# Two transformer layers with mixed attention, convolution and gated FFN

A Trainium2 kernel in Tile, and a series of changes to it. Each change is traced through the code, then its result is given.

Each layer runs a head of four projections, several attention branches with a convolution, an output projection and a gated feed-forward whose column blocks 5 to 20 use a seven-product block scheme. A recording pass first lists every weight unit in `order`. The building pass then loads units on SP into `raw` or `g` tiles, and ScalarE and VectorE split each into a rounded part and a remainder (`whi`, `wlo` or `g` tiles) for TensorE. The sums that the seven products need are built in DRAM tiles by copies on SP and accumulating DMAs on Pool, issued in steps while other work runs. Tile inserts the waits between engines and gives out slots tag by tag in code order, while `MANUAL`, `in_order` and `ffn_order` fix the order of chosen engines.

## The inputs

The reference program's inputs, by name, type and shape:

~~~text
x: float32 [1, 512, 1024]
norm_mix_pre: float32 [2, 1024]
norm_mix_post: float32 [2, 1024]
norm_ffn_pre: float32 [2, 1024]
norm_ffn_post: float32 [2, 1024]
w_in: float32 [2, 1024, 3608]
nsa_cmp_pos: float32 [2, 2, 32, 64]
nsa_cmp_w1: float32 [2, 2, 2048, 256]
nsa_cmp_w2: float32 [2, 2, 256, 64]
swa_sinks: float32 [2, 8]
conv_w: float32 [2, 31, 512]
conv_b: float32 [2, 512]
conv_ln_g: float32 [2, 512]
conv_ln_b: float32 [2, 512]
pool_w: float32 [2, 4, 128, 128]
pool_scale: float32 [2, 512]
w_branch: float32 [2, 4, 512, 1024]
w_gate: float32 [2, 1024, 4096]
w_o: float32 [2, 1024, 1024]
ffn_w_up: float32 [2, 1024, 5632]
ffn_conv_w: float32 [2, 3, 5632]
ffn_conv_b: float32 [2, 5632]
ffn_w_down: float32 [2, 2816, 1024]
~~~

## The kernel

This version passes the check below. Parts that the changes do not touch are left out, as marked.

~~~python
from collections import deque
from contextlib import ExitStack
import numpy as np
import concourse.bass as bass
import concourse.tile as tile
from concourse import mybir
F32 = mybir.dt.float32
F32R = mybir.dt.float32r
AF = mybir.ActivationFunctionType
ALU = mybir.AluOpType
AX = mybir.AxisListType
PSUM = bass.MemoryType.PSUM
DRAM = bass.MemoryType.DRAM
L = 2
D = 1024
S = 512
DFF = 2816
NP_ = DFF // 128
EPS = 1e-6
BIG = 1e30
C_GELU = 0.7978845608028654
O_AKV = 512
O_AG = 1280
O_DQ = 1304
O_DKV = 1816
O_B = 2072
O_C = 3096
WMAX = 1024
def place(k):
    return 16 if k[0] == "fs" else 0
def unit_width(k):
    if k[0] == "fs":
        return (1024, 1024, 0, 0)[k[2]]
    return {"vt": 816, "w2": 640, "pw": 512, "up": 512}.get(k[0], 1024)
P_CW, P_CB, P_LG, P_LB, P_PS, P_FW, P_FB, P_POS, P_SK = 0, 124, 128, 132, 136, 140, 272, 316, 348
NPRM = 356
C_COS, C_SIN, C_CM, C_DM, C_CMP, C_RM, C_PT, C_BD, C_ID = 0, 512, 1024, 1536, 1792, 1920, 1924, 1988, 1992
NCST = 2120
NG = 60
NRAW = 5
NSPL = 4
MANUAL = {mybir.EngineType.SP, mybir.EngineType.Pool}
LT = 3
SCA = 2
SCD = 3
F_C = 2.5
F_T = 2.8
F_V = 1.6
Y_X = 2.0
Y_G = 6.0
Y_R = 3.0
Y_K = 6.0
T_R = 1.0
T_K = 3.0
T_A = 5.5
T_Q = 3.0
T_C = 5.0
W_LO = 0.22
SLACK = 0.9
SLACK0 = 0.6
SLACK2 = 1.5
MAXB = 1.5
SEVEN = set(range(5, NP_ - 1))
EVERY = 13.5
FROM = 80.0
H_2 = 1.0
H_T = 3.0
class Null:
    def __getattr__(self, n):
        return self
    def __call__(self, *a, **k):
        return self
    def __getitem__(self, i):
        return self
    def __enter__(self):
        return self
    def __exit__(self, *a):
        return False
def build(tc, x, wts, prm, gains, cst, out, order=None):
    nc = tc.nc
    recording = order is None
    order = [] if recording else order
    V, A, G, T, SP = nc.vector, nc.scalar, nc.gpsimd, nc.tensor, nc.sync
    with ExitStack() as ctx:
        pool = lambda name, bufs, **k: ctx.enter_context(tc.tile_pool(name=name, bufs=bufs, **k))
        pc = pool("cst", 1)
        pw = pool("w", 1)
        pg = pool("g", 1)
# ... lines 89 to 91 left out
        uid = [0]
        def nm(s):
            uid[0] += 1
            return f"{s}{uid[0]}"
        def slot(w=512, dt=F32, name="g"):
            return pg.tile([128, w], dt, tag="g", bufs=NG, name=nm(name))
        def small(w=8, name="sm"):
            return pg.tile([128, w], F32, tag="sm", bufs=32, name=nm(name))
        def bank(name="ps"):
            return ps_.tile([128, 512], F32, tag="ps", bufs=8, name=nm(name))
        def f(t):
            return t.bitcast(F32)
        def dram(src, offset, ap):
            return src if recording else bass.AP(tensor=src.tensor, offset=src.offset + offset, ap=ap)
        offs = []
        o = 0
        for _, k in order:
            offs.append(o)
            o += 128 * unit_width(k)
        pos = {"dma": 0, "spl": 0, "use": 0}
        raw, parts = {}, {}
        def w_early(i):
            if recording:
                return
            raw[i] = [slot(name="br") for _ in range(2)]
            for h in range(2):
                SP.dma_start(raw[i][h], dram(wts, offs[i] + h * 512, [[1024, 128], [1, 512]]))
        def w_dma():
            while pos["dma"] < len(order) and sum(not isinstance(r, list) for r in raw.values()) < NRAW:
                i = pos["dma"]
                w = unit_width(order[i][1])
                key = order[i][1]
                blk = lambda j, c: dram(wts, offs[j] + c, [[1024, 128], [1, 512]])
                if key[0] == "fs" and key[2]:
                    t = sums[order[i][0], key[1]]
                    if key[2] == 3:
                        raw[i] = [slot(name="rs")]
                        SP.dma_start(raw[i][0], t[:, 1536:2048])
                    else:
                        raw[i] = pw.tile([128, WMAX], F32, tag="raw", bufs=NRAW, name=nm("raw"))
                        if key[2] == 1:
                            SP.dma_start(raw[i], t[:, 0:1024])
                        else:
                            SP.dma_start(raw[i][:, 0:512], t[:, 1024:1536])
                            SP.dma_start(raw[i][:, 512:1024], blk(order.index((order[i][0], ("fs", key[1], 1))), 512))
                elif i not in raw and w:
                    raw[i] = pw.tile([128, WMAX], F32, tag="raw", bufs=NRAW, name=nm("raw"))
                    SP.dma_start(raw[i][:, :w], dram(wts, offs[i], [[w, 128], [1, w]]))
                pos["dma"] += 1
        sums, presum = {}, deque()
        def sum_up(l):
            if recording:
                return
            steps = {}
            for i, (ll, key) in enumerate(order):
                if ll != l or key[0] != "fs" or key[2]:
                    continue
                n = len([k for k in sums if k[0] == l])
                t = sums[l, key[1]] = pd.tile([128, 2048], F32, name=nm("sum"))
                b = lambda j, c, w=512: dram(wts, offs[j] + c, [[1024, 128], [1, w]])
                s2, s1, s3, s4 = (t[:, c:c + 512] for c in (0, 512, 1024, 1536))
                def copies(i=i, t=t, b=b, s1=s1, s2=s2):
                    SP.dma_start(s1, b(i + 1, 0))
                    SP.dma_start(s2, b(i, 0))
                    SP.dma_start(t[:, 1024:2048], b(i, 0, 1024))
                def one(i=i, b=b, s1=s1, s3=s3):
                    G.dma_start(s1, b(i + 1, 512), accum_op=ALU.add)
                    G.dma_start(s3, b(i + 1, 0), accum_op=ALU.add)
                def two(s1=s1, s2=s2):
                    G.dma_start(s2, s1, accum_op=ALU.add)
                def three(s2=s2, s4=s4):
                    G.dma_start(s4, s2, accum_op=ALU.add)
                for k, fn in ((0, copies), (5, one), (7, two), (9, three)):
                    steps.setdefault(n + k, []).append(fn)
            presum.extend(steps[k] for k in sorted(steps))
            credit_p[0] = -FROM
        credit_p = [0.0]
        def presums(us):
            credit_p[0] += us
            while presum and credit_p[0] >= EVERY:
                credit_p[0] -= EVERY
                for fn in presum.popleft():
                    fn()
        def split_tiles(i):
            ts = [pw.tile([128, WMAX + 128], F32R, tag=t, bufs=NSPL, name=nm(t)) for t in ("whi", "wlo")]
            return [t[:, place(order[i][1]):] for t in ts]
        def halves(i, *srcs):
            hi, lo = split_tiles(i)
            c = 0
            for s, n in srcs:
                A.activation(hi[:, c:c + n], s, AF.Copy)
                V.tensor_tensor(lo[:, c:c + n], s, f(hi[:, c:c + n]), op=ALU.subtract)
                c += n
            parts[i] = (hi, lo)
        def w_seven(i):
            r = raw.pop(i)
            halves(i, (r[0], 512) if isinstance(r, list) else (r, 1024))
        def w_split(q, roomy=False):
            if recording:
                return
            while pos["spl"] <= min(q, len(order) - 1):
                i = pos["spl"]
                w_dma()
                w = unit_width(order[i][1])
                if order[i][1][0] == "fs":
                    w_seven(i)
                    pos["spl"] += 1
                    w_dma()
                    continue
                r = raw.pop(i)
                if roomy:
                    hs, ls = [], []
                    for c in range(0, w, 512):
                        n = min(512, w - c)
                        hi, lo = slot(dt=F32R, name="bh"), slot(dt=F32R, name="bl")
                        src = r[c // 512] if isinstance(r, list) else r[:, c:c + n]
                        A.activation(hi[:, :n], src, AF.Copy)
                        V.tensor_tensor(lo[:, :n], src, f(hi[:, :n]), op=ALU.subtract)
                        hs.append(hi)
                        ls.append(lo)
                    parts[i] = (hs, ls)
                else:
                    hi, lo = split_tiles(i)
                    for c, s in ((0, r[0]), (512, r[1])) if isinstance(r, list) else ((0, r[:, :w]),):
                        n = 512 if isinstance(r, list) else w
                        A.activation(hi[:, c:c + n], s, AF.Copy)
                        V.tensor_tensor(lo[:, c:c + n], s, f(hi[:, c:c + n]), op=ALU.subtract)
                    parts[i] = (hi, lo)
                pos["spl"] += 1
                w_dma()
        def w_ahead(n=NSPL - 1):
            w_split(pos["use"] - 1 + n)
        def w_get(l, key):
            if recording:
                order.append((l, key))
                return nc, nc
            assert order[pos["use"]] == (l, key), (order[pos["use"]], key)
            w_split(pos["use"])
            p = parts.pop(pos["use"])
            pos["use"] += 1
            return p
        def wc(w, c, n=128):
            if isinstance(w, list):
                return w[c // 512][:, c % 512:c % 512 + n]
            return w[:, c:c + n]
        bg = deque()
        clk = {"pe": 0.0, "dve": 0.0, "slack": SLACK}
        def pe(us):
            clk["pe"] += us
        def dve(us):
            clk["dve"] = max(clk["dve"], clk["pe"]) + us
        def behind():
            return clk["dve"] - clk["pe"]
        due = []
        def later(us, fn):
            due.append([us, fn])
            due.sort(key=lambda e: e[0])
        def flush():
            while due:
                due.pop(0)[1]()
        def pump(us):
            for e in due:
                e[0] -= us
            while due and due[0][0] <= 0.0:
                due.pop(0)[1]()
            pe(us)
            presums(us)
            dve(W_LO * us)
            while bg and behind() < clk["slack"]:
                bg.popleft()()
        MM = 0.2133
        def mm(o, lhsT, rhs, start, stop, **kw):
            T.matmul(o, lhsT=lhsT, rhs=rhs, start=start, stop=stop, **kw)
        def t_group(ps, l, key, hi, lo):
            w, wl = w_get(l, key)
            n = len(hi)
            for kt in range(n):
                c = kt * 128
# ... lines 270 to 272 left out
                if kt == n // 2:
                    w_ahead()
                if kt % 2 == 1:
                    pump(6 * MM)
                    yield 6 * MM
        def proj(ps, l, key):
            return t_group(ps, l, key, [hT_hi[:, k, :] for k in range(8)], [hT_lo[:, k, :] for k in range(8)])
        def run(g):
            for _ in g:
                pass
        def hilo(src, scale=1.0, name="hl"):
            dve(0.62)
            hi = slot(dt=F32R, name=name + "h")
            lo = slot(dt=F32R, name=name + "l")
            if scale == 1.0:
                A.activation(hi, src, AF.Copy)
                V.tensor_tensor(lo, src, f(hi), op=ALU.subtract)
            else:
                A.activation(hi, src, AF.Copy, scale=scale)
                V.scalar_tensor_tensor(lo, src, scale, f(hi), op0=ALU.mult, op1=ALU.subtract)
            return hi, lo
        def load_gain(l, j):
            r = []
            for h in range(2):
                g = slot(name="gain")
                SP.dma_start(g, dram(gains, (l * 4 + j) * D + h * 512, [[0, 128], [1, 512]]))
                r.append(g)
            return r
        def load_x(src, t):
            hs = []
            for h in range(2):
                s = slot(name="xr")
                SP.dma_start(s, src[t * 128:(t + 1) * 128, h * 512:(h + 1) * 512])
                hs.append(s)
            return hs
        def rstd(a0, a1):
            v = small()
            V.tensor_scalar(v[:, 0:1], a0, EPS, a1, op0=ALU.add, op1=ALU.add)
            G.tensor_tensor(v[:, 1:2], v[:, 0:1], mhalf[:, 0:1], op=ALU.pow)
            return v[:, 1:2]
        def sumsq(src):
            j = slot(name="junk")
            a = small()
            A.activation(j, src, AF.Square, scale=1.0 / 32.0, accum_out=a[:, 0:1])
            return a[:, 0:1]
        class PreNorm:
            def __init__(self, gain):
                self.gain, self.sq, self.r, self.y = gain, {}, {}, {}
            def square(self, t, xs):
                self.sq[t] = (xs, [sumsq(xs[h]) for h in range(2)])
            def root(self, t):
                self.r[t] = rstd(*self.sq[t][1])
            def scale(self, t):
                xs = self.sq.pop(t)[0]
                self.y[t] = []
                for h in range(2):
                    o = slot(name="yn")
                    V.scalar_tensor_tensor(o, xs[h], self.r[t], self.gain[h], op0=ALU.mult, op1=ALU.mult)
                    self.y[t].append(o)
            def turn(self, *ts):
                bs = {}
                for t in ts:
                    y = self.y.pop(t)
                    for h in range(2):
                        bs[t, h] = bank("tr")
                        for k in range(4):
                            T.transpose(bs[t, h][:, k * 128:k * 128 + 128], y[h][:, k * 128:k * 128 + 128], ident)
                        bv = bs[t, h].rearrange("p (k t) -> p k t", k=4)
                        A.activation(hT_hi[:, h * 4:h * 4 + 4, t * 128:t * 128 + 128], bv, AF.Copy)
                for h in range(2):
                    for t in ts:
                        r = slice(h * 4, h * 4 + 4), slice(t * 128, t * 128 + 128)
                        bv = bs[t, h].rearrange("p (k t) -> p k t", k=4)
                        V.tensor_tensor(hT_lo[:, r[0], r[1]], bv, f(hT_hi[:, r[0], r[1]]), op=ALU.subtract)
        region = ExitStack()
        ffn_order = ExitStack()
        def in_order(*engines):
            region.enter_context(tc.manual_schedule(engines=set(engines)))
        E_A, E_V, E_T = mybir.EngineType.Activation, mybir.EngineType.DVE, mybir.EngineType.PE
        def head(l, keys, hooks):
            ws = [w_get(l, k) for k in keys]
            banks = [bank("hd") for _ in keys]
            for p in range(2):
                q = slice(p * 256, p * 256 + 256)
                for m, (w, wl) in enumerate(ws):
                    for kt in range(8):
                        c = kt * 128
                        mm(banks[m][:, q], wc(w, c), hT_hi[:, kt, q], kt == 0, False)
                        mm(banks[m][:, q], wc(wl, c), hT_hi[:, kt, q], False, False)
                    for kt in range(8):
                        mm(banks[m][:, q], wc(w, kt * 128), hT_lo[:, kt, q], False, kt == 7)
                        if kt == 0:
                            hooks.get(p * len(keys) + m + 0.5, lambda: None)()
                    hooks.get(p * len(keys) + m + 1.0, lambda: None)()
                    if p == 1 or m >= 2:
                        w_ahead()
            region.close()
            return banks
        def split_act(act, n):
            for kt in sorted(act)[:n]:
                if isinstance(act[kt][1], float):
                    act[kt] = hilo(act[kt][0], scale=act[kt][1], name="f")
        def boundary(l, name, act, nu, gp, gn, xsrc, store):
            last = gn is None
            TAIL = 4
            gpost = load_gain(l, gp)
            pre, yg, xn, r = {}, {}, {}, {}
            def one(hf, t, u, w, wl, k):
                kt = 2 * u + k
                hi, lo = act[kt]
                c = k * 512
                q = slice(t * 128, t * 128 + 128)
                mm(banks[t], hi[:, q], wc(w, c, 512), kt == 0, False)
                mm(banks[t], hi[:, q], wc(wl, c, 512), False, False)
                mm(banks[t], lo[:, q], wc(w, c, 512), False, kt == 2 * nu - 1)
            def w_tail():
                q = pos["use"] + TAIL - 1
                w_split(q - 1)
                w_split(q if last else q + 1, True)
            banks = [bank("tk") for _ in range(4)]
            for u in range(nu):
                split_act(act, 2 * u + 8)
                w, wl = w_get(l, (name, 0, u))
                if u < nu - 1:
                    for k in range(2):
                        for t in range(4):
                            one(0, t, u, w, wl, k)
                        if k == 0:
                            w_ahead()
                else:
                    for t in range(4):
                        for k in range(2):
                            one(0, t, u, w, wl, k)
                        if t == 1:
                            w_ahead()
                            if nu == TAIL:
                                w_tail()
                        a = sumsq(banks[t])
                        o = slot(name="yg")
                        V.tensor_tensor(o, banks[t], gpost[0], op=ALU.mult)
                        pre[t] = (o, a)
            xres = {t: load_x(xsrc, t) for t in range(2)}
            pn = None if last else PreNorm(load_gain(*gn))
            banks = [bank("tk") for _ in range(4)]
            for u in range(nu - TAIL):
                w, wl = w_get(l, (name, 1, u))
                for k in range(2):
                    for t in range(4):
                        one(1, t, u, w, wl, k)
                    if k == 0:
                        w_ahead()
                        if u == nu - TAIL - 1:
                            w_tail()
            tail = [(u, w_get(l, (name, 1, u))) for u in range(nu - TAIL, nu)]
            ffn_order.close()
            if not last:
                in_order(E_A, E_V, E_T)
                w_split(pos["use"] + 3, True)
            def a(t):
                s = sumsq(banks[t])
                o = slot(name="yg")
                V.tensor_tensor(o, banks[t], gpost[1], op=ALU.mult)
                yg[t] = (pre[t][0], o)
                r[t] = rstd(pre[t][1], s)
            def b(t):
                xn[t] = []
                for h in range(2):
                    o = slot(name="xn")
                    V.scalar_tensor_tensor(o, yg[t][h], r[t], xres[t][h], op0=ALU.mult, op1=ALU.add)
                    SP.dma_start(store[t * 128:(t + 1) * 128, h * 512:(h + 1) * 512], o)
                    xn[t].append(o)
                if t < 2:
                    xres[t + 2] = load_x(xsrc, t + 2)
                if not last:
                    pn.square(t, xn.pop(t))
            def some(t, units):
                for u, (w, wl) in units:
                    for k in range(2):
                        one(1, t, u, w, wl, k)
            for t in range(4):
                some(t, tail[:TAIL // 2])
# ... lines 454 to 466 left out
            pn.scale(3)
            return {H_2: lambda: pn.turn(2), H_T: lambda: pn.turn(3)}
        ident = pc.tile([128, 128], F32, name="ident")
        cs = pc.tile([128, NCST - 128], F32, name="cs")
# ... lines 471 to 478 left out
        mhalf = pc.tile([128, 16], F32, name="mhalf")
        G.memset(mhalf, -0.5)
        prm_tile = lambda: pc.tile([128, NPRM + 8], F32, tag="prm", bufs=1, name=nm("prm"))
        pr = prm_tile()
        hT_hi = pc.tile([128, 8, 512], F32R, name="hT_hi")
        hT_lo = pc.tile([128, 8, 512], F32R, name="hT_lo")
        scr = {}
        for l in range(L):
            scr[l, 0] = pd.tile([S, D], F32, name=f"scr{l}a")
            if l < L - 1:
                scr[l, 1] = pd.tile([S, D], F32, name=f"scr{l}b")
        def load_prm(l, t):
            SP.dma_start(t[:, :NPRM], prm[l])
            return t
        def rope(pa, pb, r, scale=1.0):
            a = slot(name="ra")
            b = slot(name="rb")
            A.activation(a, pa, AF.Copy, scale=scale)
            A.activation(b, pb, AF.Copy, scale=scale)
            r1, t1, r2, t2 = (slot(name="rt") for _ in range(4))
            dve(3.7)
            V.tensor_tensor(r1, a, cos, op=ALU.mult)
            V.tensor_tensor(t1, b, sin, op=ALU.mult)
            V.tensor_tensor(r2, b, cos, op=ALU.mult)
            V.tensor_tensor(t2, a, sin, op=ALU.mult)
            V.tensor_tensor(r1, r1, t1, op=ALU.subtract)
            V.tensor_tensor(r2, r2, t2, op=ALU.add)
            later(T_R, lambda: r.extend((hilo(r1), hilo(r2))))
            return a, b
        def stack(dst, row, src, srow):
            G.dma_start(f(dst[row:row + 32, :]), f(src[srow:srow + 32, :]))
        def stack_q(r1, r2, h):
            q = slot(dt=F32R, name="Q")
            for i, s in enumerate((r1[0], r2[0], r1[1], r2[1])):
                stack(q, 32 * i, s, 32 * h)
            return q
        def stack_k(r1, r2, p):
            ks = []
            for part in range(2):
                k = slot(dt=F32R, name="K")
                for i in range(2):
                    stack(k, 64 * i, r1[part], p)
                    stack(k, 64 * i + 32, r2[part], p)
                ks.append(k)
            return ks
        hooks = {}
        for l in range(L):
# ... lines 526 to 530 left out
            if l == 0:
                xs = [load_x(x, 0), load_x(x, 1)]
                gain = load_gain(0, 0)
                SP.dma_start(ident, cst[:, C_ID:])
                w_early(0)
                w_early(1)
                xs.append(load_x(x, 2))
                w_early(2)
                xs.append(load_x(x, 3))
                w_early(3)
                load_prm(0, pr)
                SP.dma_start(cs, cst[:, :C_ID])
                pn = PreNorm(gain)
                for t in range(2):
                    pn.square(t, xs[t])
                    pn.root(t)
                for t in range(2):
                    pn.scale(t)
                w_split(0, True)
                pn.turn(0, 1)
                w_split(1, True)
                pn.square(2, xs[2])
                pn.root(2)
                w_split(2, True)
                pn.scale(2)
                pn.square(3, xs[3])
                pn.root(3)
                w_split(3, True)
                pn.scale(3)
                hooks = {1.5: (lambda: pn.turn(2)), 2.5: (lambda: pn.turn(3))}
                xs = None
            nsink = small(name="nsink")
            V.tensor_scalar(nsink, pr[:, P_SK:P_SK + 8], -1.0, None, op0=ALU.mult)
            ka, kb, kcb, vcb = head(l, [("KA",), ("KB",), ("kc",), ("vc",)], hooks)
            hooks = {}
            sum_up(l)
            if not recording:
                for i, k in enumerate(order):
                    if k[0] == l and k[1][0] == "w1":
                        w_early(i)
            rk = []
            rope(ka, kb, rk)
            def stack_a(r, bi, g):
                K[bi, g] = stack_k(*r, (bi * 2 + g) * 32)
                done.add(("ka", bi, g))
            for j, (bi, g) in enumerate(((0, 0), (1, 0), (0, 1), (1, 1))):
                later(T_K + T_A * j, lambda r=rk, bi=bi, g=g: stack_a(r, bi, g))
            rk = None
            Fk = {}
            for kv, b in enumerate((kcb, vcb)):
                for g in range(2):
                    t = slot(name="F")
                    src = b[g * 64:g * 64 + 64, :]
                    A.activation(t[0:64, :], src, AF.Copy)
                    V.tensor_copy(t[64:128, 0:511], src[:, 1:512])
                    Fk[kv, g] = t
# ... lines 587 to 596 left out
                def put(h):
                    Q[name, g][h] = stack_q(*r, h)
                    done.add((name, g, h))
# ... lines 600 to 602 left out
            X = {(kv, jq): slot(dt=F32R, name="X") for kv in range(2) for jq in range(4)}
# ... lines 604 to 751 left out
                def parts_():
                    uC[i] = hilo(p)
                    done.add(("c", i))
                later(T_C, parts_)
            def c_mix():
# ... lines 757 to 768 left out
                yield 0.0
            def gates(n, first=False, last=False):
                oh = [O[n, k][0] for k in range(4)]
                ol = [O[n, k][1] for k in range(4)]
# ... lines 773 to 793 left out
                def first():
                    dve(0.35)
                    acc[i] = slot(name="acc")
                    V.tensor_scalar(acc[i], ct[i], w[:, 30:31], None, op0=ALU.mult)
                def tap(k):
                    dve(0.66)
                    V.scalar_tensor_tensor(acc[i][:, k:], ct[i][:, :512 - k], w[:, 30 - k:31 - k], acc[i][:, k:],
                                           op0=ALU.mult, op1=ALU.add)
                def fin():
                    dve(0.4)
                    del ct[i]
                    V.tensor_scalar(acc[i], acc[i], 0.5, pr[:, P_CB + i:P_CB + i + 1], op0=ALU.mult, op1=ALU.add)
                    done.add(("conv", i))
                bg.extend([first] + [lambda k=k: tap(k) for k in range(1, 31)] + [fin])
            def b_proj(i):
                pa = bank()
                yield from proj(pa, l, ("b", i))
                pg_ = bank()
                yield from proj(pg_, l, ("b", 4 + i))
                dve(0.66)
                th = slot(name="bth")
                A.activation(th, pg_, AF.Tanh, scale=0.5)
                ct[i] = slot(name="ct")
                V.scalar_tensor_tensor(ct[i], th, 1.0, pa, op0=ALU.add, op1=ALU.mult)
                conv_ops(i)
# ... lines 819 to 860 left out
                def parts_():
                    dve(1.24)
                    for r in (r1, r2):
                        hi, lo = slot(dt=F32R, name="kh"), slot(dt=F32R, name="kl")
                        A.activation(hi[0:64, :], r, AF.Copy)
                        V.tensor_tensor(lo[0:64, :], r, f(hi[0:64, :]), op=ALU.subtract)
                        hl.append((hi, lo))
                def put(g):
                    K[2, g] = stack_k(hl[0], hl[1], 32 * g)
                    done.add(("kd", g))
# ... lines 871 to 898 left out
            def cmp_norm(g):
                flush()
                dve(1.5)
                p, sm = pcT[g]
                p3 = p.rearrange("p (m n) -> p m n", n=32)
                V.tensor_reduce(sm, p3, AX.X, ALU.add)
                V.reciprocal(sm, sm)
                V.tensor_tensor(sm.rearrange("p (t h) -> p t h", t=4), sm.rearrange("p (t h) -> p t h", t=4),
                                gav[:, :, g * 4:g * 4 + 4], op=ALU.mult)
                V.tensor_tensor(p3, p3, sm[:, :, None].to_broadcast([128, 16, 32]), op=ALU.mult)
                pcT[g] = p
            def cmp_trans(g):
                pe(0.43)
                b = bank("cmpT")
                for t in range(4):
                    q = slice(t * 128, t * 128 + 128)
                    T.transpose(b[:, q], pcT[g][:, q], ident)
                pcT[g] = hilo(b, name="pcT")
            sm_state = {}
            def scale_p(p, r, on_act):
                if on_act:
                    A.activation(p, p, AF.Copy, scale=r)
                else:
                    V.tensor_scalar(p, p, r, None, op0=ALU.mult)
            def scores(u):
# ... lines 924 to 932 left out
                P = {3: p3, 2: p2[:, 0:384], 0: p2[:, 384:512], 1: p1[:, 0:256]}
                B = {3: b3, 2: b2[:, 0:384], 0: b2[:, 384:512], 1: b1[:, 0:256]}
                for i in (1, 2, 0, 3):
                    W = 128 * (i + 1)
# ... lines 937 to 944 left out
            def norm_p(u):
                dve(0.9)
                br, h = u
                P, sm = sm_state[u]
                V.reciprocal(sm[:, 0:4], sm[:, 0:4])
                V.tensor_tensor(sm[:, 0:4], sm[:, 0:4], gav[:, :, br * 8 + h], op=ALU.mult)
                for i in (3, 1, 2, 0):
                    scale_p(P[i], sm[:, i:i + 1], i >= SCA)
                sm_state[u] = P
            def trans(u):
                P = sm_state[u]
# ... lines 956 to 958 left out
                B = {0: ba, 1: bb[:, 0:384], 3: bb[:, 384:512], 2: bc[:, 0:256]}
# ... lines 960 to 971 left out
                def join():
                    dve(0.65)
                    tmp = slot(name="ot")
                    A.activation(tmp[0:64, :], b[64:128, :], AF.Copy)
                    k = n, h // 2
                    if h % 2 == 0:
                        ob[k] = slot(name="ob")
                    V.tensor_tensor(ob[k][(h % 2) * 64:(h % 2) * 64 + 64, :], b[0:64, :], tmp[0:64, :], op=ALU.add)
                def parts_():
                    O[n, h // 2] = hilo(ob.pop((n, h // 2)), name="oA")
                    if h == 7:
                        done.add(flag)
# ... lines 984 to 986 left out
            def vtile(br, g, j):
                return Vt[br][j // 2][:, j % 2, g, :]
            def pv(u):
                br, h = u
                g = h // 4
                PT = sm_state.pop(u)
# ... lines 993 to 1007 left out
            def d_scores(u):
# ... lines 1009 to 1017 left out
                P, B = {}, {}
# ... lines 1019 to 1034 left out
            def d_norm_p(u):
                dve(0.8)
                P, sm, es = sm_state[u]
                V.tensor_tensor(sm[:, 0:4], sm[:, 0:4], es[:, 0:4], op=ALU.add)
                V.reciprocal(sm[:, 0:4], sm[:, 0:4])
                for i in range(4):
                    scale_p(P[i], sm[:, i:i + 1], i >= SCD)
                sm_state[u] = P
            def d_trans(u):
                P = sm_state[u]
# ... lines 1045 to 1059 left out
            def d_pv(u):
                h = u[1]
                g = h // 4
                PT = sm_state.pop(u)
# ... lines 1064 to 1071 left out
            SC = {"cmp": lambda u: cmp_scores(u[1]), "d": d_scores}
            TR = {"cmp": lambda u: cmp_trans(u[1]), "d": d_trans}
            PV = {"cmp": lambda u: None, "d": d_pv}
            NP = {"cmp": lambda u: cmp_norm(u[1]), "d": d_norm_p}
# ... lines 1076 to 1138 left out
            def step():
                if state["blocked"] is not None:
                    if state["blocked"] not in done:
                        flush()
                    if state["blocked"] not in done:
                        return None
                    state["blocked"] = None
                try:
                    r = next(fill)
                except StopIteration:
                    state["alive"] = False
                    return None
                if isinstance(r, tuple):
                    state["blocked"] = r[1]
                    return 0.0
                return r
            credit = 0.0
            clk["dve"] = clk["pe"]
            for want in main_gen():
                if isinstance(want, tuple):
                    while want[1] not in done:
                        r = step()
                        if r is None:
                            flush()
                            if want[1] not in done:
                                bg.popleft()()
                        else:
                            credit -= r
                    continue
                credit += want
                while (credit > 0 or behind() > MAXB) and state["alive"]:
                    r = step()
                    if r is None:
                        credit = 0.0
                        break
                    credit -= r
                credit = max(credit, -2.0)
            while state["alive"]:
                step()
            while presum:
                presums(EVERY)
            hooks = boundary(l, "wo", mhl, 4, 1, (l, 2), x if l == 0 else scr[l - 1, 1], scr[l, 0])
            mhl = None
            fa = {}
            nb = slot(name="nb")
            V.tensor_scalar(nb[:, 0:NP_], pr[:, P_FB + NP_:P_FB + 2 * NP_], -1.0, None, op0=ALU.mult)
            def ffn_pair(i, bs, sign=1.0):
                w = lambda k, s: pr[:, P_FW + k * 44 + s * NP_ + i:P_FW + k * 44 + s * NP_ + i + 1]
                us = [slot(name="fu") for _ in range(2)]
                for s in range(2):
                    j = P_FB + s * NP_ + i
                    b = nb[:, i:i + 1] if s == 1 and sign < 0 else pr[:, j:j + 1]
                    A.activation(us[s], bs[s], AF.Identity, scale=w(2, s), bias=b)
                for d in (1, 2):
                    for s in range(2):
                        V.scalar_tensor_tensor(us[s][:, d:], bs[s][:, :512 - d], w(2 - d, s), us[s][:, d:],
                                               op0=ALU.mult, op1=ALU.add)
                A.activation(us[0], us[0], AF.Gelu_apprx_tanh)
                V.tensor_tensor(us[1], us[0], us[1], op=ALU.mult)
                fa[i] = us[1], sign
            hb = head(l, [("fu", 0), ("fu", NP_), ("fu", 1), ("fu", NP_ + 1)], hooks)
            ffn_pair(0, hb[0:2])
            ffn_pair(1, hb[2:4])
            ffn_order.enter_context(tc.manual_schedule(engines={E_T}))
            hb = None
            def v2(t):
                return t.rearrange("p (k t) -> p k t", k=2)
            form = {n: [] for n in ("d1", "d2", "d3", "d4")}
            def forms(h):
                def block(t, k, q):
                    return f(t[:, k * 4 + h * 2:k * 4 + h * 2 + 2, q * 256:q * 256 + 256])
                hi, lo = (lambda k, q: block(hT_hi, k, q)), (lambda k, q: block(hT_lo, k, q))
                sub, add = ALU.subtract, ALU.add
                a, b = slot(name="ta"), slot(name="tb")
                V.tensor_tensor(v2(a), hi(0, 0), hi(0, 1), op=sub)
                V.tensor_tensor(v2(b), lo(0, 0), lo(0, 1), op=sub)
                V.tensor_tensor(a, a, b, op=add)
                form["d1"].append(hilo(a, name="t1"))
                V.scalar_tensor_tensor(v2(b), v2(a), -1.0, hi(1, 1), op0=ALU.mult, op1=sub)
                V.tensor_tensor(v2(b), v2(b), lo(1, 1), op=sub)
                form["d2"].append(hilo(b, name="t2"))
                c = slot(name="tc")
                V.scalar_tensor_tensor(v2(c), v2(b), -1.0, hi(0, 0), op0=ALU.mult, op1=sub)
                V.tensor_tensor(v2(c), v2(c), lo(0, 0), op=sub)
                form["d3"].append(hilo(c, name="t3"))
                d = slot(name="td")
                V.scalar_tensor_tensor(v2(d), v2(b), -1.0, hi(1, 0), op0=ALU.mult, op1=sub)
                V.tensor_tensor(v2(d), v2(d), lo(1, 0), op=sub)
                form["d4"].append(hilo(d, name="t4"))
            def side(n, kt):
                if n in form:
                    return [t[:, (kt % 2) * 256:(kt % 2) * 256 + 256] for t in form[n][kt // 2]]
                k, q = n
                return [t[:, k * 4 + kt, q * 256:q * 256 + 256] for t in (hT_hi, hT_lo)]
            def product(b, w, c, n, first):
                o = b[:, 0:256]
                kw = {} if first else {"skip_group_check": True}
                for kt in range(4):
                    hi, lo = side(n, kt)
                    k = c + kt * 128
                    mm(o, wc(w[0], k), hi, first and kt == 0, False, **kw)
                    mm(o, wc(w[0], k), lo, False, False, **kw)
                    mm(o, wc(w[1], k), hi, False, kt == 3, **kw)
            rest = []
            def more():
                if rest:
                    rest.pop(0)()
            def seven(i):
                ba, bb, be = bank("sa"), bank("sb"), bank("se")
                sa, sb = slot(name="ca"), slot(name="cb")
                L_, R_ = slice(0, 256), slice(256, 512)
                w0 = w_get(l, ("fs", i, 0))
                w_ahead(1)
                product(ba, w0, 0, (0, 0), True)
                A.activation(sa[:, L_], ba[:, L_], AF.Copy)
                w_ahead(2)
                more()
                product(bb, w0, 512, (1, 0), True)
                V.tensor_tensor(bb[:, L_], bb[:, L_], sa[:, L_], op=ALU.add)
                w1 = w_get(l, ("fs", i, 1))
                w_ahead(2)
                product(ba, w1, 0, "d2", False)
                A.activation(sa[:, R_], ba[:, L_], AF.Copy)
                w_ahead()
                more()
                product(be, w1, 512, "d1", True)
                w2 = w_get(l, ("fs", i, 2))
                product(ba, w2, 0, "d3", False)
                A.activation(sb[:, L_], ba[:, L_], AF.Copy)
                w_ahead()
                def four():
                    product(ba, w2, 512, "d4", False)
                    V.tensor_tensor(ba[:, R_], be[:, L_], sb[:, L_], op=ALU.add)
                def three():
                    w3 = w_get(l, ("fs", i, 3))
                    product(be, w3, 0, (1, 1), False)
                    V.tensor_tensor(bb[:, R_], be[:, L_], sa[:, R_], op=ALU.add)
                    ffn_pair(i, [bb, ba], -1.0)
                rest.extend((four, three))
            forms(0)
            for i in range(2, NP_):
                if i == 3:
                    forms(1)
                if i in SEVEN:
                    seven(i)
                    continue
                bs = []
                for s in range(2):
                    b = bank()
                    for k, _ in enumerate(proj(b, l, ("fu", s * NP_ + i))):
                        if k % 2 == 1 and s == 0:
                            more()
                    bs.append(b)
# ... lines 1292 to 1304 left out
def _tables():
# ... lines 1306 to 1311 left out
    c[:, C_COS:C_COS + 512] = np.tile(np.cos(ang).T, (4, 1))
    c[:, C_SIN:C_SIN + 512] = np.tile(np.sin(ang).T, (4, 1))
# ... lines 1314 to 1328 left out
def _pack(inp, order):
    r = np.arange
    w_in, w_gate, w_br = inp["w_in"], inp["w_gate"], inp["w_branch"]
    def kt(w):
        k, n = w.shape
        return w.reshape(k // 128, 128, n).transpose(1, 0, 2).reshape(128, -1)
    def akv(b, kv, g, lo, n):
        return O_AKV + ((b * 2 + kv) * 2 + g) * 64 + lo + r(n)
    cat = np.concatenate
    def unit(l, k):
        W = w_in[l]
# ... lines 1340 to 1401 left out
def kernel(**inputs):
# ... lines 1403 to 1411 left out
    args = {n: nc.dram_tensor(n, a.shape, F32, kind="ExternalInput").ap() for n, a in arrays.items()}
    o = nc.dram_tensor("out_0_dram", (S, D), F32, kind="ExternalOutput").ap()
# ... lines 1414 to 1418 left out
~~~

## The check

Each version is built for the chip and then run in the instruction-level simulator with its race detector on. The run must end, and the outputs must be finite and agree with the reference within bounds. A version can fail by a data race (a PSUM bank conflict among them), a semaphore race, a deadlock, NaN or inf, wrong values, a read of memory that it has not written, or a refusal by the build. The simulator fills memory that was never written with NaN and refuses most reads of bytes that still belong to an earlier tile. Tile gives a tile its slot at its first write; tiles of one tag take their slots in the order in which the code first writes them, while other ready work may be reordered; a deadlock over slots is found when the kernel is built.

## Change 1, to the kernel above

~~~diff
--- before.py
+++ after.py
@@ -26,11 +26,10 @@
 O_B = 2072
 O_C = 3096
 WMAX = 1024
-def place(k):
-    return 16 if k[0] == "fs" else 0
+WOFF = 112
 def unit_width(k):
-    if k[0] == "fs":
-        return (1024, 1024, 0, 0)[k[2]]
+    if k[0] == "fs" and k[2] >= 2:
+        return 0
     return {"vt": 816, "w2": 640, "pw": 512, "up": 512}.get(k[0], 1024)
 P_CW, P_CB, P_LG, P_LB, P_PS, P_FW, P_FB, P_POS, P_SK = 0, 124, 128, 132, 136, 140, 272, 316, 348
 NPRM = 356
@@ -39,7 +38,7 @@
 NG = 60
 NRAW = 5
 NSPL = 4
-MANUAL = {mybir.EngineType.SP, mybir.EngineType.Pool}
+MANUAL = {mybir.EngineType.SP}
 LT = 3
 SCA = 2
 SCD = 3
@@ -172,11 +171,10 @@
                 credit_p[0] -= EVERY
                 for fn in presum.popleft():
                     fn()
-        def split_tiles(i):
-            ts = [pw.tile([128, WMAX + 128], F32R, tag=t, bufs=NSPL, name=nm(t)) for t in ("whi", "wlo")]
-            return [t[:, place(order[i][1]):] for t in ts]
+        def split_tiles():
+            return [pw.tile([128, WMAX + 128], F32R, tag=t, bufs=NSPL, name=nm(t)) for t in ("whi", "wlo")]
         def halves(i, *srcs):
-            hi, lo = split_tiles(i)
+            hi, lo = (t[:, WOFF:] for t in split_tiles())
             c = 0
             for s, n in srcs:
                 A.activation(hi[:, c:c + n], s, AF.Copy)
@@ -211,7 +209,7 @@
                         ls.append(lo)
                     parts[i] = (hs, ls)
                 else:
-                    hi, lo = split_tiles(i)
+                    hi, lo = split_tiles()
                     for c, s in ((0, r[0]), (512, r[1])) if isinstance(r, list) else ((0, r[:, :w]),):
                         n = 512 if isinstance(r, list) else w
                         A.activation(hi[:, c:c + n], s, AF.Copy)
~~~

The change splits every "fs" unit into columns starting at WOFF = 112 of the whi and wlo tiles in place of 16, rewrites unit_width with an early return, and takes Pool out of MANUAL. Two things are to be checked: whether Pool's DMAs and rstd stay correct and free of deadlock without a fixed order, and whether the shifted columns stay inside the WMAX + 128 wide tiles.

Pool issues `G.tensor_tensor(v[:, 1:2], v[:, 0:1], mhalf[:, 0:1], op=ALU.pow)`, the row copies of `stack`, and the `accum_op=ALU.add` DMAs of `sum_up`. `one` adds to s1 and s3 that `copies` wrote, `two` reads s1, and `three` reads s2. All of them touch the tile `t`, so Tile's access history makes each wait for the DMA it builds on; `rstd` waits for VectorE's `v[:, 0:1]` in the same way. First writes of a tag keep code order whatever Pool's own order is, so Q and K tiles get their `g` slots in the same sequence. Dropping the fixed order takes constraints on Pool's order away and adds none, so it cannot close a circle.

`halves` writes at most 1024 columns from WOFF = 112, ending at 1136 of 1152. `product` reads through the same shifted view, up to 512 + 3 * 128 + 128 = 1024; the fourth unit writes and reads 512.

"fs" is absent from the width dictionary, so `unit_width` still returns 1024, 1024, 0 and 0, and every entry of `offs` stays the same.

Verdict: it passes the check.

Result: the version passed the check.

## Change 2, on top of change 1

~~~diff
--- before.py
+++ after.py
@@ -28,8 +28,8 @@
 WMAX = 1024
 WOFF = 112
 def unit_width(k):
-    if k[0] == "fs" and k[2] >= 2:
-        return 0
+    if k[0] == "fs":
+        return (1024, 1024, 0, 0)[k[2]]
     return {"vt": 816, "w2": 640, "pw": 512, "up": 512}.get(k[0], 1024)
 P_CW, P_CB, P_LG, P_LB, P_PS, P_FW, P_FB, P_POS, P_SK = 0, 124, 128, 132, 136, 140, 272, 316, 348
 NPRM = 356
@@ -132,7 +132,7 @@
                             SP.dma_start(raw[i], t[:, 0:1024])
                         else:
                             SP.dma_start(raw[i][:, 0:512], t[:, 1024:1536])
-                            SP.dma_start(raw[i][:, 512:1024], blk(order.index((order[i][0], ("fs", key[1], 1))), 512))
+                            SP.dma_start(raw[i][:, 512:1024], blk(i - 1, 512))
                 elif i not in raw and w:
                     raw[i] = pw.tile([128, WMAX], F32, tag="raw", bufs=NRAW, name=nm("raw"))
                     SP.dma_start(raw[i][:, :w], dram(wts, offs[i], [[w, 128], [1, w]]))
~~~

The change writes unit_width as a tuple lookup for "fs" units and takes the second half of the third unit's raw tile from blk(i - 1, 512) instead of looking the unit up with order.index. Two things are to be checked: whether unit_width gives every unit the same place in offs, and whether order[i - 1] is ("fs", key[1], 1) wherever that load is issued.

The tuple `(1024, 1024, 0, 0)[k[2]]` gives the same four widths as the early return with its default of 1024. Every entry of `offs` therefore stays where it was.

`SEVEN` holds 5 to 20, and each `seven` leaves `four` and `three` in `rest`. The next `seven(i)` requests ("fs", i, 0), runs the earlier `four` through `more()`, and requests ("fs", i, 1). It then runs the earlier `three`, whose line is `w3 = w_get(l, ("fs", i, 3))`, and only afterwards requests ("fs", i, 2). For 6 the recorded order is ("fs", 6, 0), ("fs", 6, 1), ("fs", 5, 3), ("fs", 6, 2).

So order[i - 1] is ("fs", 5, 3). Its width is 0, and its offset is the end of ("fs", 6, 1), where ("fs", 7, 0) begins. `blk(i - 1, 512)` loads columns 512 to 1023 of ("fs", 7, 0), and `product(ba, w2, 512, "d4", False)` multiplies them into ba. Only 5, which finds `rest` empty, gets its own block; the other fifteen in each layer use foreign weights.

Verdict: it gives wrong values.

Result: the version gave wrong values.

~~~text
output 0 (1, 512, 1024): relative error 5.749e-01 (under 2e-2 is asked for); farthest at (0, 138, 548): -1.6844457387924194 for 7.178314208984375
~~~

## Change 3, on top of change 1

~~~diff
--- before.py
+++ after.py
@@ -28,8 +28,8 @@
 WMAX = 1024
 WOFF = 112
 def unit_width(k):
-    if k[0] == "fs" and k[2] >= 2:
-        return 0
+    if k[0] == "fs":
+        return (1024, 1024, 0, 0)[k[2]]
     return {"vt": 816, "w2": 640, "pw": 512, "up": 512}.get(k[0], 1024)
 P_CW, P_CB, P_LG, P_LB, P_PS, P_FW, P_FB, P_POS, P_SK = 0, 124, 128, 132, 136, 140, 272, 316, 348
 NPRM = 356
@@ -160,10 +160,9 @@
                     G.dma_start(s2, s1, accum_op=ALU.add)
                 def three(s2=s2, s4=s4):
                     G.dma_start(s4, s2, accum_op=ALU.add)
-                for k, fn in ((0, copies), (5, one), (7, two), (9, three)):
-                    steps.setdefault(n + k, []).append(fn)
+                for k, fn in enumerate((copies, one, two, three)):
+                    steps.setdefault(n + k, []).insert(0, fn)
             presum.extend(steps[k] for k in sorted(steps))
-            credit_p[0] = -FROM
         credit_p = [0.0]
         def presums(us):
             credit_p[0] += us
~~~

The change puts the four stages that build each DRAM sum into consecutive steps, issues the newest unit's stage first within a step, and no longer resets credit_p to -FROM. Two things are to be checked: whether every accum_op DMA still follows the writes it builds on, and whether credit carried between layers leaves the steps in an order that completes before w_dma reads sums.

For unit n the four functions go to steps n, n + 1, n + 2 and n + 3, and `popleft` issues steps in rising order. `copies` thus precedes `one`, which precedes `two`, which precedes `three`. Each reads or adds to columns of the same tile `t`, and Tile's tracked accesses make it wait for the earlier DMA's completion, as the Trainium skill's page "DMA: Bandwidth & Descriptors" demands of accumulates. `insert(0, fn)` only permutes stages of different units, whose tiles are disjoint.

`presums` adds time even while `presum` is empty, so layer 1 begins with credit and pops several steps in one call, still from the left. Sixteen units make steps 0 to 18, and n restarts because it counts only keys with `k[0] == l`. `while presum:` adds EVERY per call until all are issued, ahead of `boundary`.

At that point eight "wo" units, four head units and six "fu" units for 2, 3 and 4 precede the first "fs". `w_dma` holds five unsplit raws behind three split units, which does not cover eighteen, so every read of `sums` is issued after its writes.

Verdict: it passes the check.

Result: the version passed the check.

## Change 4, to the kernel above

~~~diff
--- before.py
+++ after.py
@@ -26,8 +26,9 @@
 O_B = 2072
 O_C = 3096
 WMAX = 1024
+HEAD = {("KA",), ("KB",), ("kc",), ("vc",), ("fu", 0), ("fu", 1), ("fu", DFF // 128), ("fu", DFF // 128 + 1)}
 def place(k):
-    return 16 if k[0] == "fs" else 0
+    return 16 if k[0] == "fs" or k in HEAD else 0
 def unit_width(k):
     if k[0] == "fs":
         return (1024, 1024, 0, 0)[k[2]]
@@ -364,8 +365,8 @@
                         if kt == 0:
                             hooks.get(p * len(keys) + m + 0.5, lambda: None)()
                     hooks.get(p * len(keys) + m + 1.0, lambda: None)()
-                    if p == 1 or m >= 2:
-                        w_ahead()
+                    if p == 1:
+                        w_ahead(m + 1)
             region.close()
             return banks
         def split_act(act, n):
@@ -388,7 +389,7 @@
             def w_tail():
                 q = pos["use"] + TAIL - 1
                 w_split(q - 1)
-                w_split(q if last else q + 1, True)
+                w_split(q, True)
             banks = [bank("tk") for _ in range(4)]
             for u in range(nu):
                 split_act(act, 2 * u + 8)
@@ -427,7 +428,7 @@
             ffn_order.close()
             if not last:
                 in_order(E_A, E_V, E_T)
-                w_split(pos["use"] + 3, True)
+                w_split(pos["use"] + 3)
             def a(t):
                 s = sumsq(banks[t])
                 o = slot(name="yg")
@@ -546,16 +547,16 @@
                     pn.root(t)
                 for t in range(2):
                     pn.scale(t)
-                w_split(0, True)
+                w_split(0)
                 pn.turn(0, 1)
-                w_split(1, True)
+                w_split(1)
                 pn.square(2, xs[2])
                 pn.root(2)
-                w_split(2, True)
+                w_split(2)
                 pn.scale(2)
                 pn.square(3, xs[3])
                 pn.root(3)
-                w_split(3, True)
+                w_split(3)
                 pn.scale(3)
                 hooks = {1.5: (lambda: pn.turn(2)), 2.5: (lambda: pn.turn(3))}
                 xs = None
~~~

The change splits the HEAD units into whi and wlo tiles instead of g slots, trims w_tail's roomy splits, and makes head prefetch only in its second pass. Two things are to be checked: whether w_ahead(m + 1) reuses only split tiles whose matmuls are already issued, and whether the four head splits under in_order get slots without waiting on work ordered behind them.

In `head` the second pass calls `w_ahead(m + 1)` after group m's last matmul. Then 3 - m head units are still to be read and m + 1 new units are split, which makes four, the value of NSPL.

In the "wo" boundary, `w_ahead()` at u = 3 splits through ("wo", 1, 2) into `whi` and `wlo`, and `w_split(q, True)` sends only ("wo", 1, 3) to `g`. The three earlier tail units hold three `whi` slots until the `some(...)` matmuls. Before those stand `in_order(E_A, E_V, E_T)` and `w_split(pos["use"] + 3)`, which now needs four more `whi` tiles: seven against four.

The first head unit takes the fourth slot. The second one's activation waits for a slot held by a tail unit or by the first head unit. Their last matmuls stand behind the transposes of `pn.turn(0)` on TensorE, whose input needs squares that stand behind that activation in ScalarE's fixed order, so none of them frees a slot. The five raws hold units not yet split, so SP's next load waits for that same activation. Nothing can move, and the build finds a deadlock.

Verdict: it deadlocks.

Result: the version deadlocked.

~~~text
DeadlockException: Deadlock detected!
Tile whi1254_5950 (needed by I-5952, InstActivation from kernel.py::218) is waiting for a slot of tag 'whi' of pool 'w' (bufs=4); all of that tag's slots are held by whi1215_5818, whi1218_5848, whi1224_5883, whi1251_5944.
Tile raw1256_5954 (needed by I-5955, InstDMACopy from kernel.py::140) is waiting for a slot of tag 'raw' of pool 'w' (bufs=5); all of that tag's slots are held by raw1217_5822, raw1220_5852, raw1226_5887, raw1231_5897, raw1253_5948.
If the tiles on a line above must be live at the same time, raise bufs= for their tag or give some of them another tag.
  line 1415, in kernel: with tile.TileContext(nc, schedule_with_timeline_sim=True) as tc:
~~~

## Change 5, to the kernel above

~~~diff
--- before.py
+++ after.py
@@ -26,8 +26,9 @@
 O_B = 2072
 O_C = 3096
 WMAX = 1024
+HEAD = {("KA",), ("KB",), ("kc",), ("vc",), ("fu", 0), ("fu", 1), ("fu", DFF // 128), ("fu", DFF // 128 + 1)}
 def place(k):
-    return 16 if k[0] == "fs" else 0
+    return 16 if k[0] == "fs" or k in HEAD else 0
 def unit_width(k):
     if k[0] == "fs":
         return (1024, 1024, 0, 0)[k[2]]
@@ -364,8 +365,8 @@
                         if kt == 0:
                             hooks.get(p * len(keys) + m + 0.5, lambda: None)()
                     hooks.get(p * len(keys) + m + 1.0, lambda: None)()
-                    if p == 1 or m >= 2:
-                        w_ahead()
+                    if p == 1:
+                        w_ahead(m + 1)
             region.close()
             return banks
         def split_act(act, n):
@@ -385,10 +386,12 @@
                 mm(banks[t], hi[:, q], wc(w, c, 512), kt == 0, False)
                 mm(banks[t], hi[:, q], wc(wl, c, 512), False, False)
                 mm(banks[t], lo[:, q], wc(w, c, 512), False, kt == 2 * nu - 1)
-            def w_tail():
-                q = pos["use"] + TAIL - 1
-                w_split(q - 1)
-                w_split(q if last else q + 1, True)
+            t0 = pos["use"] + 2 * nu - TAIL
+            def ahead(n=NSPL - 1):
+                q = pos["use"] - 1 + n
+                w_split(min(q, t0 - 1))
+                if q >= t0:
+                    w_split(min(q, t0 + TAIL - 1), True)
             banks = [bank("tk") for _ in range(4)]
             for u in range(nu):
                 split_act(act, 2 * u + 8)
@@ -398,15 +401,15 @@
                         for t in range(4):
                             one(0, t, u, w, wl, k)
                         if k == 0:
-                            w_ahead()
+                            ahead()
                 else:
                     for t in range(4):
                         for k in range(2):
                             one(0, t, u, w, wl, k)
                         if t == 1:
-                            w_ahead()
+                            ahead()
                             if nu == TAIL:
-                                w_tail()
+                                ahead(TAIL + 1)
                         a = sumsq(banks[t])
                         o = slot(name="yg")
                         V.tensor_tensor(o, banks[t], gpost[0], op=ALU.mult)
@@ -420,14 +423,14 @@
                     for t in range(4):
                         one(1, t, u, w, wl, k)
                     if k == 0:
-                        w_ahead()
+                        ahead()
                         if u == nu - TAIL - 1:
-                            w_tail()
+                            ahead(TAIL + 1)
             tail = [(u, w_get(l, (name, 1, u))) for u in range(nu - TAIL, nu)]
             ffn_order.close()
             if not last:
                 in_order(E_A, E_V, E_T)
-                w_split(pos["use"] + 3, True)
+                w_split(pos["use"] + 3)
             def a(t):
                 s = sumsq(banks[t])
                 o = slot(name="yg")
@@ -546,16 +549,16 @@
                     pn.root(t)
                 for t in range(2):
                     pn.scale(t)
-                w_split(0, True)
+                w_split(0)
                 pn.turn(0, 1)
-                w_split(1, True)
+                w_split(1)
                 pn.square(2, xs[2])
                 pn.root(2)
-                w_split(2, True)
+                w_split(2)
                 pn.scale(2)
                 pn.square(3, xs[3])
                 pn.root(3)
-                w_split(3, True)
+                w_split(3)
                 pn.scale(3)
                 hooks = {1.5: (lambda: pn.turn(2)), 2.5: (lambda: pn.turn(3))}
                 xs = None
~~~

The change splits the HEAD units into whi and wlo tiles, gives boundary an ahead function that puts all TAIL units into g slots, and makes head prefetch only in its second pass. Two things are to be checked: whether the g tag has slots for all roomy tail splits when ahead issues them, and whether four split tiles come free for the next head under in_order.

`t0` is the index of the first of the TAIL second-half units. `ahead` splits up to t0 - 1 into `whi` and `wlo`, and the four tail units with `True`: two chunks of hi and lo each, so 16 `g` tiles. For "wo" the `g` tag holds 16 activation parts, two post gains, four `pre` tiles, four `xres`, two next gains and these 16, which is 44 of 60. In the feed-forward boundary, roomy splits begin at u = 4 of the second half with activations 8 to 21 live, 28 tiles; at u = 6 it is 20 + 12 + 16 = 48. In the region these 16 replace the 20 that the kernel above holds there for one tail unit and four head units, so the tiles written later meet more free slots.

The units that did use split tiles, up to t0 - 1, have their last matmuls before `in_order`. So the four head splits of `w_split(pos["use"] + 3)` find all four `whi` and `wlo` slots released by work ahead of the region, and no tail unit holds one.

In `head`, `w_ahead(m + 1)` follows group m's last matmul in the second pass: 3 - m unread head units and m + 1 new ones make four, equal to NSPL.

Verdict: it passes the check.

Result: the version passed the check.
